# A change to a kernel

A Trainium2 kernel in raw Bass. Each change is traced through the code before it is run; then its result is given, and at the end why.

## The inputs

From the reference program:

~~~python
D_MODEL = 1024
BATCH = 1
SEQ = 512
DEPTH = 1
SSM_HEADS = 16
SSM_HEAD_DIM = 64
SSM_WIDTH = SSM_HEADS * SSM_HEAD_DIM
SSM_GROUPS = 2
SSM_STATE = 128
CONV_WIDTH = 4
CHUNK = 128
CONV_DIM = SSM_WIDTH + 2 * SSM_GROUPS * SSM_STATE
ATT_HEADS = 16
ATT_HEAD_DIM = 64
ATT_WIDTH = ATT_HEADS * ATT_HEAD_DIM
Q_BLOCK = 128
MIX_WIDTH = SSM_WIDTH + ATT_WIDTH
D_FF = 4 * D_MODEL
SPLITS = [SSM_WIDTH,
          SSM_WIDTH + CONV_DIM,
          SSM_WIDTH + CONV_DIM + SSM_HEADS,
          SSM_WIDTH + CONV_DIM + SSM_HEADS + ATT_WIDTH,
          SSM_WIDTH + CONV_DIM + SSM_HEADS + 2 * ATT_WIDTH,
          SSM_WIDTH + CONV_DIM + SSM_HEADS + 3 * ATT_WIDTH]
IN_COLS = SPLITS[-1] + ATT_HEADS
DEEPNORM_ALPHA = (2.0 * DEPTH) ** 0.25
DEEPNORM_BETA = (8.0 * DEPTH) ** -0.25
LN_EPS = 1e-5
RMS_EPS = 1e-5
CHUNK_2 = 64
N_PREV_CHUNKS = 8
BAND = N_PREV_CHUNKS + 1
D_MIX = D_MODEL
HEAD_DIM = 64
ATTN_WIDTH = D_MIX // 2
N_ATTN_HEADS = ATTN_WIDTH // HEAD_DIM
CONV_K = 3
def setup_inputs(seed=0):
    out = dict(first_inputs(seed))
    for name, value in second_inputs(seed + 1).items():
        if name != "x":
            out[name + "_2"] = value
    return out
def setup_inputs(seed=0):
    import zlib
    import numpy as np
    out = dict(_drawn_inputs(seed))
    spreads = {}
    factors = {'b_ada': 2.808,
     'conv_b': 8.0,
     'ssm_norm_w': 2.728,
     'ln1_b': 4.015,
     'ln2_b': 4.179,
     'q_norm_g_2': 8.0,
     'k_norm_g_2': 8.0,
     'rel_bias_2': 8.0}
    for name, (base, spread) in spreads.items():
        noise = np.random.default_rng([zlib.crc32(name.encode()), seed]).standard_normal(out[name].shape)
        drawn = base * np.exp(spread * noise) if base else spread * noise
        out[name] = __import__('jax').numpy.asarray(drawn.astype(out[name].dtype))
    for name, factor in factors.items():
        out[name] = (out[name] * factor).astype(out[name].dtype)
    return out
~~~

## The kernel

This version passes the check below. Parts that the changes do not touch are left out, as marked.

~~~python
from contextlib import ExitStack
import numpy as np
import concourse.bass as bass
from concourse import mybir
F32 = mybir.dt.float32
F32R = mybir.dt.float32r
ALU = mybir.AluOpType
ACT = mybir.ActivationFunctionType
AX = mybir.AxisListType.X
P = 128
S = 512
D = 1024
TB = S // P
KT = D // P
SSM_W, SSM_H, HD, ST = 1024, 16, 64, 128
# ... lines 16 to 20 left out
C_Q = C_DT + SSM_H
# ... lines 22 to 34 left out
U_XBC = 1
DT_W = 64
U_Z = U_XBC + 6
U_QK = U_Z + 4
# ... lines 39 to 102 left out
def build(nc, x, c, w_ada, b_ada, w_in, conv_w, conv_b, dt_bias, a_log, d_skip, ssm_norm_w, f_bias,
# ... lines 104 to 106 left out
    with ExitStack() as ctx:
# ... lines 108 to 184 left out
        dsk = sb("dsk", [P, SSM_H])
        dta = tmp[:, 0].rearrange("p (a b) -> p a b", a=8)
        ex2 = sb("ex", [P, 2, 3, SSM_H])
# ... lines 188 to 205 left out
        z_lo = sem("z_lo")
# ... lines 207 to 226 left out
        bc_sub, bc_exp, score_made = sem("bc_sub"), sem("bc_exp"), sem("score_made")
# ... lines 228 to 298 left out
        def _(sp):
# ... lines 300 to 357 left out
            four_rows(U_Z, w_in_v, 0, C_Z)
# ... lines 359 to 402 left out
        def _(pool):
# ... lines 404 to 451 left out
                    ins = pool.tensor_tensor(w_lo[:, u0 % 2, cols], raw[:, u0 % 2, cols], w_hi[:, u0 % 2, cols].bitcast(F32), ALU.subtract)
                    ins.then_inc(lo_part if part < 3 else w_lo_made, 1)
            def lo(u0, i=0, per=0, parts=None, turn=None):
                pool.wait_ge(w_hi_made, at(i, per, u0 + 1))
                for part in range(4):
                    if part == 2 and turn is not None:
                        for t in range(2):
                            ln_root(turn, t)
                    cols = slice(512 * part, 512 * part + 512)
                    if part and parts:
                        last.then_inc(parts, 1)
                    last = pool.tensor_tensor(w_lo[:, u0 % 2, cols], raw[:, u0 % 2, cols], w_hi[:, u0 % 2, cols].bitcast(F32), ALU.subtract)
                last.then_inc(w_lo_made, 1)
            def save_rows():
                pool.wait_ge(scanned, 5)
                pool.dma_start(acs_d, dtf[0:16, 1, :]).then_inc(acs_out, 16)
                hi_part, rest = dtf[32:48, 3, :], dtf[32:48, 4, :]
                pool.wait_ge(w_lo_made, U_XBC + 5)
                pool.tensor_copy(hi_part.bitcast(F32R), dtf[32:48, 1, :]).then_inc(cum_hi, 1)
                pool.wait_ge(cum_hi, 1)
                pool.tensor_tensor(rest.bitcast(F32R), dtf[32:48, 1, :], hi_part, ALU.subtract).then_inc(cum_hi, 1)
                pool.wait_ge(cum_hi, 2)
                pool.dma_start(ncum_d[0], hi_part.bitcast(F32R)).then_inc(cum_out, 16)
                pool.dma_start(ncum_d[1], rest.bitcast(F32R)).then_inc(cum_out, 16)
            def cum_rows(pair):
                if pair >= 2:
                    pool.wait_ge(s_mm, 2 * pair)
                for half in range(2):
                    hc, _ = k_pair(pair, half)
                    o = HD - HD * half
                    pool.dma_start(hc[o:o + 2], ncum_d[:, 2 * pair + half, :]).then_inc(cum_in[pair % 2], 16)
            def constant_halves():
                pool.wait_ge(ada_sum, 4)
                pool.wait_ge(xs_made, 10)
                pool.wait_ge(cb_done, 2)
                pool.wait_ge(w_lo_made, U_QK)
                for half in range(2):
                    for n in range(2):
                        one = ones[other(half), :].unsqueeze(1).broadcast_to([HD, TB, P])
                        pool.tensor_copy(q_pair(n, half)[1][other(half)].rearrange("p (a b) -> p a b", a=TB), one).then_inc(ones_set, 1)
                        pool.wait_ge(ones_set, 2 * half + n + 1)
                        pool.tensor_scalar(k_pair(n, half)[0][other(half)].rearrange("p (a b) -> p a b", a=TB), one, 0.0, None, ALU.mult)                            .then_inc(zeros_set, 1)
                        pool.wait_ge(zeros_set, 2 * half + n + 1)
            def load_row(n, src):
                pool.dma_start(row[:, n], bass.AP(src.tensor, 0, [[0, P], [1, D]])).then_inc(rows_in, 16)
            def relative():
                pool.wait_ge(rel_raw, 16)
                pool.wait_ge(w_lo_made, U_QK1 + 2)
                pool.memset(rel_row[32:32 + H2, 0:P], 0.0).then_inc(ext_made, 1)
                pool.wait_ge(ext_made, 1)
                link(pool.tensor_scalar(rel_row[0:H2, 0:255], rel_row[0:H2, 0:255], rel_row[0:H2, 255:256], None, ALU.subtract))
                pool.memset(rel_row[0:H2, 255:256], 0.0).then_inc(ext_made, 1)
                pool.wait_ge(ext_made, 2)
                pool.dma_start(ext_d[:, 1:NREL], rel_row[0:H2, 0:256]).then_inc(ext_out, 16)
                pool.dma_start(ext_d[:, NREL:NREL + P], rel_row[32:32 + H2, 0:P]).then_inc(ext_out, 16)
            def pool_weights():
                link(pool.memset(poolw[:], 0.0))
                for g in range(4):
                    po = HD * (g % 2)
                    pool.dma_start(poolw[po:po + HD, g // 2, po:po + HD], pool_w_2[0, g]).then_inc(pool_in, 16)
            def relative_tiles():
                pool.wait_ge(ext_out, 32)
                pool.wait_ge(sum_made, 8)
                for n in range(2):
                    pool.dma_start(relt[:, n], bass.AP(ext_d.tensor, 1 + CLIP * n, [[1, P], [512, H2], [1, P]]))\
                        .then_inc(rel_in, 16)
            def relative_mask():
                pool.wait_ge(rel_in, 32)
                pool.memset(relt[0:64, 0, :, 0:64], NEG).then_inc(rel_made, 1)
            constants()
            pool.wait_ge(dt_hi_made, 1)
            pool.tensor_tensor(dt_lo, dt_raw, dt_hi.bitcast(F32), ALU.subtract).then_inc(dt_made, 1)
            for part in range(4):
                if part % 2 == 0:
                    pool.wait_ge(w_hi_made, 1 + part // 2)
                cols = slice(512 * part, 512 * part + 512)
                ins = pool.tensor_tensor(w_lo[:, U_XBC % 2, cols], raw[:, U_XBC % 2, cols], w_hi[:, U_XBC % 2, cols].bitcast(F32), ALU.subtract)
                ins.then_inc(x0_lo if part < 2 else w_lo_made, 1)
            for u in range(U_XBC + 1, U_XBC + 5):
                lo(u)
# ... lines 532 to 538 stand in the diff
                if u == U_V:
                    pool.wait_ge(cum_out, 32)
                    cum_rows(0)
                    cum_rows(1)
            rms_root(0, RMS_EPS)
            def add_squares(pair):
                pool.wait_ge(square_made, pair + 1)
                if pair == 1:
                    ins = pool.tensor_tensor(square_sum, tmp[:, 0], tmp[:, 1], ALU.add)
                else:
                    pool.wait_ge(square_added, pair - 1)
                    ins = pool.tensor_tensor(square_sum, square_sum, tmp[:, pair % 2], ALU.add)
                ins.then_inc(square_added, 1)
            for u in range(U_QK1, U_WO1 + 4):
                if u == U_WO1 + 2:
                    for pair in range(1, 4):
                        add_squares(pair)
                lo(u)
                if u == U_QK1 + 1:
                    relative()
                if U_QK1 + 1 <= u < U_WO1 + 1:
                    cum_rows(u - U_QK1 + 1)
            for pair in range(4, KT):
                add_squares(pair)
            pool.wait_ge(o_made, 16)
            pool.dma_start(xre, x_v).then_inc(xre_in, 16)
            lo(U_WO2)
            lo(U_WO2 + 1)
            rms_root(1, RMS_EPS)
            lo(U_WO2 + 2)
            load_row(1, ln1_g)
            load_row(2, ln1_b)
            pool_weights()
            lo(U_WO2 + 3)
            lo(U_WO2 + 4, turn=0)
            for t in range(2, TB):
                ln_root(0, t)
            both_parts(U_FF1 + 1)
            pool.memset(yacc, 0.0).then_inc(acc0, 1)
            def feed_forward(u0, n_last):
                with pool.Fori(0, QUARTERS - 1) as i:
                    for b in range(8):
                        lo(u0 + b + 2, i, 8)
                for b in range(n_last):
                    lo(u0 + 8 * (QUARTERS - 1) + b + 2)
            relative_tiles()
            feed_forward(U_FF1, 6)
            lo(U_QKV2, turn=1)
            for t in range(2, TB):
                ln_root(1, t)
            load_row(1, ln2_g)
            load_row(2, ln2_b)
            pool.wait_ge(a_lo_made, T_N2 + 4)
            both_parts(U_QKV2 + 1)
            relative_mask()
            lo(U_QKV2 + 2)
            lo(U_QKV2 + 3)
            rms_root(2, EPS2)
            lo(U_QKV2 + 4)
            head_root(0, 0)
            lo(U_QKV2 + 5)
            head_root(0, 1)
            lo(U_CP)
            for half in range(2):
                head_root(1, half)
            def short_conv(n):
                z, y, part = cp[:, 2 + n], cp[:, 4 + n], view(1536, S)
                pool.wait_ge(cp_read, 5 + n)
                link(pool.tensor_tensor(z, z, y, ALU.mult))
                link(pool.tensor_scalar(y, z, v1[:, V_CW2 + 4 + n:V_CW2 + 5 + n], None, ALU.mult))
                for lag in (1, 2):
                    w = v1[:, V_CW2 + 4 - 2 * lag + n:V_CW2 + 5 - 2 * lag + n]
                    link(pool.tensor_scalar(part[:, lag:], z[:, 0:S - lag], w, None, ALU.mult))
                    link(pool.tensor_tensor(y[:, lag:], y[:, lag:], part[:, lag:], ALU.add))
            def gate_conv(n):
                pool.wait_ge(cp_read, 7 + n)
                pool.wait_ge(a_lo_made, T_MIX + 2 + n)
                pool.tensor_tensor(tmp[:, 0], cp[:, 4 + n], cp[:, n], ALU.mult).then_inc(tile_made, 1)
            for u in range(U_CP + 1, U_WO3):
                lo(u)
# ... lines 619 to 621 left out
            lo(U_WO3)
            gate_conv(1)
            for u in range(U_WO3 + 1, U_FF2 + 2):
                lo(u)
# ... lines 626 to 630 left out
        def _(act):
# ... lines 632 to 730 left out
            def small_vectors():
# ... lines 732 to 746 left out
                act.dma_start(dsk[:, :], bass.AP(d_skip.tensor, 0, [[0, P], [1, SSM_H]])).then_inc(small_in, 16)
# ... lines 748 to 774 left out
            def read_z(d):
                for n in (2 * d, 2 * d + 1):
                    act.wait_ge(ticks, 2 * U_Z + 2 * d + 2)
# ... lines 778 to 816 left out
            hi(U_Z + 2, late=1)
            small_decays(2)
            hi(U_Z + 3)
# ... lines 820 to 1001 left out
        def _(dve):
# ... lines 1003 to 1146 left out
                if part == 0:
                    dve.wait_ge(small_in, 64)
                    dve.wait_ge(consts, 7)
                    dve.wait_ge(a_col, 1)
                    link(dve.tensor_scalar(col64[0:16, 3:4], col64[0:16, 3:4], -1.0, None, ALU.mult))
                    dve.wait_ge(ticks, 2)
                    dve.tensor_scalar(W[0], bank[0][0:64, :], col64[:, 0:1], col64[:, 1:2], ALU.add, ALU.mult).then_inc(evac[0], 4)
                    dve.wait_ge(evac[0], 4)
                    dve.scalar_tensor_tensor(W[1], W[0], -1.0, W[0], ALU.mult, ALU.max).then_inc(dtf_abs, 1)
                elif part == 1:
                    dve.wait_ge(dtf_exp, 1)
                    link(dve.tensor_scalar(W[3], W[2], 2.0, None, ALU.add))
                    link(dve.reciprocal(W[3], W[3]))
                    link(dve.tensor_tensor(W[3], W[2], W[3], ALU.mult))
                    link(dve.tensor_tensor(W[4], W[3], W[3], ALU.mult))
                    link(dve.tensor_scalar(W[5], W[4], 1.0 / 19, None, ALU.mult))
                    for n in range(17, 9, -2):
                        link(dve.scalar_tensor_tensor(W[5], W[5], 1.0 / n, W[4], ALU.add, ALU.mult))
                else:
                    for n in range(9, 1, -2):
                        link(dve.scalar_tensor_tensor(W[5], W[5], 1.0 / n, W[4], ALU.add, ALU.mult))
                    link(dve.scalar_tensor_tensor(W[5], W[5], 1.0, W[3], ALU.add, ALU.mult))
                    link(dve.tensor_scalar(W[0], W[0], 0.0, None, ALU.max))
                    link(dve.scalar_tensor_tensor(W[0], W[5], 2.0, W[0], ALU.mult, ALU.add))
                    link(dve.tensor_scalar(W[2], W[0], col64[:, 3:4], None, ALU.mult))
                    for ch in range(TB):
                        cols = slice(ch * P, ch * P + P)
                        dve.tensor_tensor_scan(dtf[0:16, 1, cols], ones[0:16, :], dtf[0:16, 2, cols], 0.0,
                                               ALU.mult, ALU.add).then_inc(scanned, 1)
                    dve.tensor_tensor_scan(dtf[32:48, 1, :], ones[32:48, 0:1].broadcast_to([16, S]), dtf[32:48, 2, :], 0.0,
                                           ALU.mult, ALU.add).then_inc(scanned, 1)
            def convolve(n):
                q = XBC_ORDER[n]
                dve.wait_ge(tap_made, n + 1)
                for lag in (1, 2, 3):
                    w = V_CONVW + (3 - lag) * CT + q
                    ins = dve.scalar_tensor_tensor(xbc[:, q, lag:], bank[XBC_BANK[n % 4]][:, 0:S - lag], v0[:, w:w + 1],
                                                   xbc[:, q, lag:], ALU.mult, ALU.add)
                    if lag < 3:
                        link(ins)
                    else:
                        ins.then_inc(evac[0], 1)
            def by_head(ap):
                return ap.rearrange("p (h d) -> p h d", d=HD)
            def per_head(ap):
                return ap.unsqueeze(2).broadcast_to([P, SSM_H, HD])
            def copy_dta():
                dve.wait_ge(dta_t, 1)
                dve.tensor_copy(dta[:].rearrange("p a b -> p (a b)"), bank[4][:]).then_inc(dta_made, 1)
                dve.wait_ge(dta_made, 1)
            def mask_cb():
                for b in range(2):
                    dve.wait_ge(cb_done, b + 1)
                    dve.tensor_tensor(cbm[:, 2 * b:2 * b + 2].rearrange("p a (g l) -> p (a g) l", g=2),
                                      bank[6 + b][:].rearrange("p (a l) -> p a l", a=4),
                                      keep.unsqueeze(1).broadcast_to([P, 4, P]), ALU.mult).then_inc(cb_evac, 1)
            def ssd():
                dve.wait_ge(cum_out, 32)
                def decay_in(ch):
                    b, acs = bc[:, ch % 2], dta[:, 4 + ch, 0:16]
                    dve.wait_ge(bc_in[ch % 2], 16 * (ch // 2 + 1))
                    if ch >= 2:
                        dve.wait_ge(prev_made, 2 * ch - 2)
                    dve.tensor_tensor(ex2[:, ch % 2, 2], b[:, :, P - 1], acs, ALU.subtract).then_inc(ex_in, 1)
                    dve.wait_ge(ex_made, 3 * ch + 3)
                    link(dve.tensor_tensor(b, b, acs.unsqueeze(2).broadcast_to([P, SSM_H, P]), ALU.subtract))
                    dve.tensor_scalar(b, b, 0.0, None, ALU.min).then_inc(bc_sub, 1)
                def inputs(ch):
                    dve.wait_ge(xs_made, 7 + ch)
                    if ch:
                        dve.wait_ge(y_mm, ch)
                    dve.tensor_tensor(by_head(xc), by_head(xs[:, ch]), per_head(dta[:, ch, 0:16]), ALU.mult).then_inc(xc_made, 1)
                    dve.wait_ge(xc_made, ch + 1)
                    if ch < TB - 1:
                        dve.tensor_tensor(by_head(xd), by_head(xc), per_head(ex2[:, ch % 2, 2]), ALU.mult).then_inc(xd_made, 1)
                decay_in(0)
                inputs(0)
                dve.wait_ge(cb_evac, 2)
                for ch in range(TB):
                    e, yc = ex2[:, ch % 2], xs[:, ch]
# ... lines 1227 to 1233 stand in the diff
                    dve.wait_ge(y_mm, ch + 1)
                    if ch:
                        for g in range(2):
                            part = slice(512 * g, 512 * g + 512)
                            d = e[:, 0, 8 * g:8 * g + 8].unsqueeze(2).broadcast_to([P, 8, HD])
                            ins = dve.tensor_tensor(by_head(off[:, part]), by_head(bank[2 + g][:]), d, ALU.mult)
                        link(ins)
                        link(dve.tensor_tensor(yc, off, yc, ALU.add))
                    for g in range(2):
                        part = slice(512 * g, 512 * g + 512)
                        dve.tensor_tensor(yc[:, part], bank[g][:], yc[:, part], ALU.add).then_inc(y_made, 1)
                    if ch < TB - 1:
                        if ch:
                            link(dve.tensor_tensor(by_head(prev), by_head(prev), per_head(e[:, 1]), ALU.mult))
                        for g in range(2):
                            part = slice(512 * g, 512 * g + 512)
                            if ch:
                                dve.tensor_tensor(prev[:, part], bank[4 + g][:], prev[:, part], ALU.add).then_inc(prev_made, 1)
                            else:
                                dve.tensor_copy(prev[:, part], bank[4 + g][:]).then_inc(prev_made, 1)
                        dve.wait_ge(prev_made, 2 * ch + 2)
                        inputs(ch + 1)
                dve.wait_ge(y_made, 2 * TB)
                for t in range(TB):
                    dve.wait_ge(z_read, 5 + t)
                    dve.tensor_tensor(xs[:, t], xs[:, t], zs[:, t], ALU.mult).then_inc(yz_made, 1)
            def split_lo(n, b):
                for half in range(2):
                    rows_ = own(half)
                    dve.wait_ge(qk_hi, 4 * n + 2 * half + 2)
                    if n % 2:
                        hc, lh = k_pair(n // 2, half)
                        dve.tensor_tensor(lh[rows_], bank[b][rows_, :], hc[rows_].bitcast(F32), ALU.subtract).then_inc(qk_lo, 1)
                    else:
                        hh, l1 = q_pair(n // 2, half)
                        dve.scalar_tensor_tensor(l1[rows_], bank[b][rows_, :], HD ** -0.5, hh[rows_].bitcast(F32),
                                                 ALU.mult, ALU.subtract).then_inc(qk_lo, 1)
            def fox_maxima(h):
                dve.wait_ge(s_mm, h + 1)
                if h == 14:
                    dve.wait_ge(col_mm, 4 + N_LATE)
                    link(dve.tensor_tensor(mod[:, 16:48], bank[6][:, ADA_COL:ADA_COL + 32], v0[:, V_BADA + 16:V_BADA + 48], ALU.add))
                for b, o, n in ((4, 256, 2), (6, 128, 1), (5, 384, 1)):
                    diagonal = bank[b][:, o:o + n * P].rearrange("p (a k) -> p a k", a=n)
                    last = dve.tensor_tensor(diagonal, diagonal, hide.unsqueeze(1).broadcast_to([P, n, P]), ALU.add)
                link(last)
                maxima(h, lambda q: bank[SB[q][0]][:, SB[q][1]:SB[q][1] + (q + 1) * P])
            def mix_lo(j):
                dve.wait_ge(a_hi_made, T_MIX + j + 1)
                dve.tensor_tensor(a_lo[1][:, MIX_K[j]], tmp[:, 0], a_hi[1][:, MIX_K[j]].bitcast(F32), ALU.subtract).then_inc(a_lo_made, 1)
            def pool_counts():
                cnt = pinv[:, 1]
                link(dve.tensor_tensor_scan(cnt, ones[:, 0:16], ones[:, 0:16], 0.0, ALU.mult, ALU.add))
                for n, po, w in ((0, 0, 2), (0, 64, 4), (1, 0, 8), (1, 64, 16)):
                    link(dve.tensor_scalar(pinv[po:po + 64, n], cnt[po:po + 64, :], float(w), None, ALU.min))
                link(dve.reciprocal(pinv[:].rearrange("p a b -> p (a b)"), pinv[:].rearrange("p a b -> p (a b)")))
            def window_sums(n):
                src, at_ = cp[:, 6 + n], 0
                for lag in (1, 2) if n == 0 else (1, 2, 4, 8):
                    dst = cp[:, at_]
                    link(dve.tensor_copy(dst[:, 0:lag], src[:, 0:lag]))
                    link(dve.tensor_tensor(dst[:, lag:], src[:, lag:], src[:, 0:S - lag], ALU.add))
                    src, at_ = dst, 1 - at_
            def pooling(n):
                u = cp[:, 6 + n]
                for po, place, w in ((0, 0, 2 if n == 0 else 8), (64, 1, 4 if n == 0 else 16)):
                    h = slice(po, po + 64)
                    link(dve.tensor_tensor(cp[h, place, 0:16], cp[h, place, 0:16], pinv[h, n], ALU.mult))
                    link(dve.tensor_tensor(u[h, 0:16], cp[h, place, 0:16], u[h, 0:16], ALU.subtract))
                    ins = dve.scalar_tensor_tensor(u[h, 16:], cp[h, place, 16:], 1.0 / w, u[h, 16:], ALU.mult, ALU.subtract)
                    if po:
                        ins.then_inc(m_made, 1)
                        dve.wait_ge(m_made, n + 1)
                    else:
                        link(ins)
            def read_pool(n):
                dve.wait_ge(m_mm, n + 1)
                dve.wait_ge(a_lo_made, T_MIX + n)
                dve.tensor_scalar(tmp[:, 0], bank[CP_BANKS[n]][:], v1[:, V_PS + n:V_PS + n + 1], None, ALU.mult).then_inc(tile_made, 1)
            def head_norm():
# ... lines 1314 to 1494 left out
        def _(pe):
# ... lines 1496 to 1663 left out
            def values(h, pT, v):
                pe.wait_ge(pt_made, 3 * h + 3)
                blocks = pT.rearrange("p (b n) -> p b n", n=P)
                for k in range(TB):
                    if k == 0:
                        pe.matmul(value_out(0), v(k), blocks[:, 0:7:6], start=True, stop=False)
                        pe.matmul(value_out(1), v(k), blocks[:, 1:4:2], start=True, stop=False)
                    else:
                        last = pe.matmul(value_out(0)[:, 1], v(k), blocks[:, 6 + k], start=False, stop=k == 3)
                        if k == 1:
                            pe.matmul(value_out(1), v(k), blocks[:, 2:5:2], start=False, stop=False)
                        elif k == 2:
                            pe.matmul(value_out(1)[:, 1], v(k), blocks[:, 5], start=False, stop=True)
                last.then_inc(o_mm, 1)
            def g_row(col, b):
                for half in range(2):
                    for k in range(4):
                        m = col + 4 * half + k
                        last = pe.matmul(bank[b + half][:, k * P:k * P + P], mod[:, m:m + 1].broadcast_to([P, P]), ident[:],
                                         start=True, stop=True)
                    last.then_inc(g_mm, 1)
            pe.wait_ge(consts, 1)
            pe.wait_ge(c_in, 16)
            pe.transpose(bank[7][:, 0:P], c_rows, ident[:]).then_inc(c_t, 1)
            pe.wait_ge(consts, 7)
            pe.wait_ge(vecs_in, 16 * 17)
            pe.wait_ge(c_made, 1)
            for n in range(2):
                last = pe.transpose(bank[7][:, P * n:P * n + P], vec_in[:, n, :], ident[:])
            last.then_inc(vecs_t, 1)
            pe.wait_ge(vecs_made, 1)
            for n in range(4):
                pe.wait_ge(ada_sum, n + 1)
                sum_columns(tmp[:, n % 2], 7, 256 + 4 * n, 4, col_mm)
            pe.wait_ge(x_in, 16)
            turn(xtok, KT - 1)
            pe.wait_ge(mod_made, 1)
            turn(xtok, 1, KT - 1)
            pe.wait_ge(dt_made, 1)
            for m in range(KT + 2):
                if m in (1, 3):
                    pe.wait_ge(x0_lo, 1 + m // 2)
                elif m in (5, 7):
                    pe.wait_ge(w_lo_made, m // 2 - 1)
                if m < KT:
                    pe.wait_ge(a_lo_made, T_H + m + 1)
                    last = three(bank[0][0:DT_W, :], dt_hi[:, m], dt_lo[:, m], a_hi[0][:, m], a_lo[0][:, m], m == 0, m == KT - 1)
                    if m in (3, 7):
                        last.then_inc(ticks, 1)
                for n in range(2):
                    if 0 <= m - 1 - n < KT:
                        last = column_step(U_XBC, n, 0, bank[XBC_BANK[n]][:], m - 1 - n)
                        if m - 1 - n == KT - 1:
                            last.then_inc(ticks, 1)
            def turn_xs(m):
                b = XS_ORDER[m]
                pe.wait_ge(conv_act, 2 if b >= 8 else 12 if b % 2 else 8)
                if m >= 2:
                    pe.wait_ge(xs_made, m - 1)
                for k in range(4):
                    if b < 8:
                        src = xbc[:, 4 * (b % 2) + k, P * (b // 2):P * (b // 2) + P]
                    else:
                        t, g = 2 * (b - 8) + k // 2, k % 2
                        src = xbc[:, 8 + g, P * t:P * t + P]
                    last = pe.transpose(bank[XS_BANKS[m % 2]][:, P * k:P * k + P], src, ident[:])
                last.then_inc(xs_t, 1)
            def products():
                pe.wait_ge(conv_act, 4)
                for b in range(2):
                    for k in range(4):
                        t, g = 2 * b + k // 2, k % 2
                        part = slice(P * t, P * t + P)
                        last = pe.matmul(bank[6 + b][:, P * k:P * k + P], xbc[:, 8 + g, part], xbc[:, 10 + g, part], start=True, stop=True)
                    last.then_inc(cb_done, 1)
            def turn_dta():
                pe.wait_ge(scanned, 5)
                pe.wait_ge(xs_made, 2)
                for b in range(8):
                    last = pe.transpose(bank[4][:, 64 * b:64 * b + 64], dtf[0:64, b // 4, P * (b % 4):P * (b % 4) + P], ident[0:64, 0:64])
# ... lines 1744 to 1758 stand in the diff
                        last = three(bank[6 + n % 2][:], a_hi[0][:, kk, a], a_lo[0][:, kk, a],
                                     w_hi[:, u % 2, w], w_lo[:, u % 2, w], kk == 0, kk == KT - 1)
                last.then_inc(ticks, 1)
            def ssd_chunk(ch):
                if ch < TB - 1:
                    pe.wait_ge(xd_made, ch + 1)
                    if ch:
                        pe.wait_ge(prev_made, 2 * ch)
                    for g in range(2):
                        last = pe.matmul(bank[4 + g][:], btok[:, ch, g, :], xd[:, 512 * g:512 * g + 512], start=True, stop=True)
                    last.then_inc(st_mm, 1)
                if ch:
                    pe.wait_ge(prev_made, 2 * ch)
                    pe.wait_ge(y_made, 2 * ch)
                    for g in range(2):
                        pe.matmul(bank[2 + g][:], xbc[:, 10 + g, P * ch:P * ch + P], prev[:, 512 * g:512 * g + 512],
                                  start=True, stop=True)
# ... lines 1776 to 1781 stand in the diff
            for n in range(2, CT):
                if n >= 3:
                    pe.wait_ge(evac[0], 4 * N_XBC[0] + n - 3)
                column_tile(U_XBC + n // 2, n % 2, 0, bank[XBC_BANK[n % 4]][:])
                if n == 5:
                    turn_xs(0)
                    turn_xs(1)
                elif n == 6:
                    products()
                elif n == 8:
                    turn_dta()
                elif n == 10:
                    pe.wait_ge(dta_made, 1)
                    turn_xs(2)
                    turn_xs(3)
            turn_xs(4)
            turn_xs(5)
            pe.wait_ge(cb_evac, 2)
            z_half(0, 0)
            for m in range(6, 10):
                turn_xs(m)
            z_half(0, 1)
            pe.wait_ge(xs_made, 10)
            ssd_chunk(0)
            for ch in range(1, TB):
                z_half(ch, 0)
                z_half(ch, 1)
                ssd_chunk(ch)
            def v_half(d, b):
                u = U_V + 2 + b
                pe.wait_ge(w_lo_made, u + 1)
                for n in range(2):
                    for k in range(4):
                        t, w, kk = 2 * (d - 2) + n, slice(512 * k, 512 * k + 512), 4 * b + k
                        a = slice(P * t, P * t + P)
                        last = three(bank[V_BANKS[d - 2][n]][:], a_hi[0][:, kk, a], a_lo[0][:, kk, a],
                                     w_hi[:, u % 2, w], w_lo[:, u % 2, w], kk == 0, kk == KT - 1)
                last.then_inc(ticks, 1)
            def fox_scores(h):
                pair, half = h // 2, h % 2
                if half == 0:
                    pe.wait_ge(cum_in[pair % 2], 32 * (pair // 2 + 1))
                    pe.wait_ge(qk_lo, 4 * pair + 4)
                hh, l1 = q_pair(pair, half)
                hc, lh = k_pair(pair, half)
                for q in range(TB):
                    b, o = SB[q]
                    rows_, n = slice(P * q, P * q + P), (q + 1) * P
                    pe.matmul(bank[b][:, o:o + n], hh[:, rows_], lh[:, 0:n], start=True, stop=False)
                    last = pe.matmul(bank[b][:, o:o + n], l1[:, rows_], hc[:, 0:n], start=False, stop=True)
                last.then_inc(s_mm, 1)
            for j in range(4):
                pe.wait_ge(z_read, 7 + min(j, 1))
                if j >= 2:
                    pe.wait_ge(qk_lo, 2 * j - 2)
                    pe.wait_ge(yz_made, 4)
                    if j == 3:
                        pe.wait_ge(a_lo_made, T_SSM + 2)
                    turn(xs, 4, 4 * (j - 2), SSM_BANKS)
                column_tile(U_QK + j // 2, j % 2, 0, bank[6 + j % 2][:])
            pe.wait_ge(a_lo_made, T_SSM + 8)
            row_half(U_V, 0, 0, 0, 0, True, False)
            pe.wait_ge(qk_lo, 8)
            late_columns(0)
            row_half(U_V, 1, 0, 0, 4, False, True)
            late_columns(1)
            pe.wait_ge(evac[0], 4 * N_V[0] + 2)
            v_half(2, 0)
            late_columns(2)
            pe.wait_ge(evac[0], 4 * (N_V[0] + 1))
            v_half(3, 0)
            late_columns(3)
            for s in range(18):
                if s == 2:
                    pe.wait_ge(evac[1], 4 * N_V[1] + 4)
                if s >= 2:
                    probs_t(s - 2, prob)
                if s < 2:
                    v_half(2 + s, 1)
                elif s < 14:
# ... lines 1862 to 2037 left out
~~~

## The check

Each version is built for the chip and then run in the instruction-level simulator with its race detector on. The run must end, and the outputs must be finite and agree with the reference within bounds. A version can fail by a data race, a semaphore race, a deadlock, NaN or inf, wrong values, a read of memory that it has not written, or a refusal by the build. The simulator fills memory that was never written with NaN and refuses most reads of bytes that still belong to an earlier tile. The race detector takes semaphore waits and drains, with what follows from them, as order. Queue order serves between TensorE's matmuls and transposes, except in the row-tile case below; on another engine it does not order a compute instruction's write after an earlier compute instruction's read, whatever the distance. It also counts as data races, when nothing orders them, two engines on one PSUM bank and 32-partition quadrant, reads included; two matmuls from different row tiles of one tiling mode into one bank and quadrant; and two Pool instructions in which different Q7 cores both read or both write the same 16 partitions, the cores being counted from each operand's start partition. A wait on an engine's compute instruction covers its earlier compute instructions. Most reads of SBUF or PSUM bytes last written under another tensor's name are refused, padding included.

## Change 1, to the kernel above

~~~diff
--- before.py
+++ after.py
@@ -532,7 +532,7 @@
             save_rows()
             lo(U_XBC + 5)
             for u in range(U_Z, U_QK):
-                lo(u, parts=z_lo if u == U_Z + 1 else None)
+                lo(u, parts=z_lo if u in (U_Z + 1, U_Z + 3) else None)
             constant_halves()
             for u in range(U_QK, U_V + 4):
                 lo(u)
@@ -1227,7 +1227,11 @@
                     dve.wait_ge(bc_exp, ch + 1)
                     b4 = bc[:, ch % 2].rearrange("p (g e) l -> p g e l", g=2)
                     c4 = cbm[:, ch].rearrange("p (g l) -> p g l", g=2).unsqueeze(2).broadcast_to([P, 2, 8, P])
-                    dve.tensor_tensor(b4, b4, c4, ALU.mult).then_inc(score_made, 1)
+                    if ch < TB - 1:
+                        dve.tensor_tensor(b4, b4, c4, ALU.mult).then_inc(score_made, 1)
+                    else:
+                        for g in range(2):
+                            dve.tensor_tensor(b4[:, g], b4[:, g], c4[:, g], ALU.mult).then_inc(score_made, 1)
                     if ch < TB - 1:
                         decay_in(ch + 1)
                     link(dve.tensor_tensor(by_head(yc), by_head(yc), per_head(dsk[:]), ALU.mult))
@@ -1744,15 +1748,15 @@
                 last.then_inc(dta_t, 1)
             def z_half(d, b):
                 u = U_Z + 2 * (d // 2) + b
-                if (d, b) != (0, 1):
+                if (d, b) not in ((0, 1), (2, 1)):
                     pe.wait_ge(w_lo_made, u + 1)
                 for n in (2 * d, 2 * d + 1):
                     if b == 0 and d:
                         pe.wait_ge(z_read, n - 1)
                     for k in range(4):
-                        if (d, b, n) == (0, 1, 0):
+                        if (d, b, n) in ((0, 1, 0), (2, 1, 4)):
                             if k < 3:
-                                pe.wait_ge(z_lo, k + 1)
+                                pe.wait_ge(z_lo, 3 * (d // 2) + k + 1)
                             else:
                                 pe.wait_ge(w_lo_made, u + 1)
                         a, w, kk = slice(P * (n % 4), P * (n % 4) + P), slice(512 * k, 512 * k + 512), 4 * b + k
@@ -1776,6 +1780,8 @@
                 pe.wait_ge(xc_made, ch + 1)
                 pe.wait_ge(score_made, ch + 1)
                 for h in range(SSM_H):
+                    if ch == TB - 1 and h == SSM_H // 2:
+                        pe.wait_ge(score_made, ch + 2)
                     last = pe.matmul(bank[h // 8][:, HD * (h % 8):HD * (h % 8) + HD], bc[:, ch % 2, h, :],
                                      xc[:, HD * h:HD * h + HD], start=True, stop=True)
                 last.then_inc(y_mm, 1)
~~~

### Trace

1. Hunks in order.
- Pool, line 535: `lo(u, parts=...)` also passes `z_lo` for U_Z + 3. It touches semaphore `z_lo` only.
- DVE, line 1230: for ch = 3 the multiply of `bc[:, 1]` by `cbm[:, 3]` becomes two instructions, each with a `score_made` increment.
- PE, `z_half`: (2, 1) loses the leading `w_lo_made` wait and gets per-part waits on `z_lo`, at n = 4.
- PE, `ssd_chunk`: one more `score_made` wait at ch = 3, h = 8.

2. Pool increments. U_XBC = 1, so U_Z = 7 and U_QK = 11. The loop runs u = 7, 8, 9, 10, and `parts` is set for 8 and 10. In `lo`, `if part and parts: last.then_inc(parts, 1)` fires at part 1, 2 and 3, each time on the preceding part's instruction. Parts 0, 1 and 2 therefore signal `z_lo`, and part 3 signals `w_lo_made`. Unit 8 brings `z_lo` to 3 and unit 10 brings it to 6. No Pool instruction gets two increments. `w_lo_made` still gains one per unit, so U_QK and later counts do not move.

3. PE waits. `u = U_Z + 2 * (d // 2) + b` gives u = 8 for (0, 1) and u = 10 for (2, 1). For d = 2 the n values are 4 and 5, so the tuple (2, 1, 4) is hit on the first n. The thresholds `3 * (d // 2) + k + 1` are 4, 5 and 6 for k = 0, 1, 2; k = 3 waits for `w_lo_made` at 11. For d = 0 they stay 1, 2, 3. Part k covers columns 512k to 512k+511, exactly the slice `w` that step k reads. Value 4 can only be unit 10's part 0, because unit 8 gives just three increments. At n = 5 there is no wait, but n = 4 has already passed all four on the same queue. (1, 1) and (3, 1) keep their leading waits, at 9 and 11.

4. Does the dropped wait also order the `w_hi` reads? At k = 0, `three` reads `w_hi[:, 0, w]`, written by ACT. Pool's `pool.wait_ge(w_hi_made, at(i, per, u0 + 1))` stands before part 0, so `z_lo` = 4 follows from `w_hi_made` at 11, the whole unit. The body of `hi` is left out, but the Pool's own subtraction already takes all four parts from that one wait. The order reaches PE through Pool's increment, so the read of `w_hi` is covered.

5. Could Pool overwrite `w_lo` slot 0 while PE still reads unit 8? Unit 10 uses slot 0, last read in `z_half(1, 1)`. The Pool write is held by the unchanged `w_hi_made` wait, and the change makes no Pool write earlier. While PE reads part 0 of slot 0, Pool writes parts 1 to 3 at other columns. The next write into that slot is unit 12, behind `w_hi_made` 13. The tick count per half is unchanged, `last.then_inc(ticks, 1)`, and each tick still follows its matmuls.

6. Can PE block on the new waits? Pool reaches unit 10 after `save_rows` and units 6 to 9, the same place from which it previously supplied `w_lo_made` 11. The `z_lo` increments come before that one. Nothing Pool needs for parts 0 to 2 is beyond what it needs for part 3, so this adds no cycle.

7. PSUM in `z_half(2, 1)`: bank 6 for n = 4, bank 7 for n = 5, accumulating kk = 4 to 7 onto kk = 0 to 3 from (2, 0). Only the waits changed. The banks were freed for unit (2, 0) by `z_read` at n - 1 = 3 and 4, and ACT's read for d = 2 waits for ticks 2·7 + 4 + 2 = 20. Starting (2, 1) earlier does not touch a bank whose previous reader is unfinished.

8. DVE split. `b4` is [P, 2, 8, P], from `bc[:, ch % 2]` as (g e). `b4[:, g]` is [P, 8, P], heads 8g to 8g+7. `c4` is [P, 2, 8, P] with a zero step on the third dim; `c4[:, g]` is [P, 8, P] of group g. Together the two products name the same elements with the same factors as one did. Operands stay in SBUF, fp32, from partition 0, and have fewer dims than before. The halves are disjoint, so no same-engine dependence arises between them, and both follow `bc_exp` at 4.

9. `score_made` counts. ch = 0, 1, 2 give 1, 2, 3. ch = 3 gives 4 after g = 0 and 5 after g = 1. PE at ch = 3 waits for `ch + 1` = 4, then runs h = 0 to 7, reading `bc[:, 1, 0:8]`. At h = 8 it waits for `ch + 2` = 5 and reads heads 8 to 15. Is 8 the group boundary? SSM_H // 2 = 8 and e runs over 8, so it is. For ch < 3 the single increment covers all 16 heads.

10. Bank conflict at ch = 3: PE writes bank 0 (h < 8) while DVE multiplies the second half. That multiply touches only SBUF. DVE's next PSUM reads, banks 2 and 3 for `off`, then 0 and 1, are behind `dve.wait_ge(y_mm, ch + 1)`, which is the last matmul's increment. Earlier reads of banks 0 and 1 are closed by `pe.wait_ge(y_made, 2 * ch)` = 6. The `xc` operand has its `xc_made` wait at 4.

11. Progress: DVE's second half has no wait before it, and DVE asks for `y_mm` 4 only after both increments. PE's wait for 5 is therefore always met.

12. Does another engine use `score_made` or `z_lo`? A waiter on `score_made` at 4 meaning the whole product would now be early. The printed lines show only PE as waiter on either. Reloads of `bc` for ch = 2 and 3 concern values below 4. Waiters in SP and ACT, if any, stand in lines left out, and no printed line shows one.

13. Are two increments in succession from one engine sound for the thresholds? The Trainium skill gives VectorE as strict FIFO, and each increment fires on its own instruction's completion. For Pool, it states that an instruction completes when all eight cores are done, with its writes landed; PE waits on each producing instruction's semaphore.

14. Weighing. Counts, slices and group boundary agree at first, middle and last trips. The riskiest new access is PE's k = 0 read of `w_hi` and `w_lo` for unit 10; it is closed by `pe.wait_ge(z_lo, 3 * (d // 2) + k + 1)` with Pool's `w_hi_made` wait before it. What remains is an unseen waiter on `score_made`. The forecast is a pass.

Verdict before the run: it passes the check (chance of passing: 90 in 100).

### Result

The version passed the check. It also gave the right result on a Trainium2 chip.

## Why change 1 passed

A near version deadlocked:

~~~text
DeadlockException: Deadlock detected!
simulate(): machine quiescent with 61 timeline(s) still parked — deadlock:
  core 0 I-1223: parked on SemWait { wait: SyncWait { sync_type: semaphore, id: 108, ant_name: Some("ticks"), wait_mode: sem_ge_imm, wait_value: Some(18), wait_reg: None }, receive_overhead_ns: 8 }
  core 0 I-2916: parked on SemWait { wait: SyncWait { sync_type: semaphore, id: 168, ant_name: Some("y_mm"), wait_mode: sem_ge_imm, wait_value: Some(2), wait_reg: None }, receive_overhead_ns: 7 }
[cut]
~~~

From that version to this one:

~~~diff
--- before.py
+++ after.py
@@ -1749,5 +1749,5 @@
             def z_half(d, b):
                 u = U_Z + 2 * (d // 2) + b
-                if b == 0:
+                if (d, b) not in ((0, 1), (2, 1)):
                     pe.wait_ge(w_lo_made, u + 1)
                 for n in (2 * d, 2 * d + 1):
@@ -1755,7 +1755,7 @@
                         pe.wait_ge(z_read, n - 1)
                     for k in range(4):
-                        if b == 1 and n == 2 * d:
+                        if (d, b, n) in ((0, 1, 0), (2, 1, 4)):
                             if k < 3:
-                                pe.wait_ge(z_lo, 3 * d + k + 1)
+                                pe.wait_ge(z_lo, 3 * (d // 2) + k + 1)
                             else:
                                 pe.wait_ge(w_lo_made, u + 1)
~~~

The easiest place to break was pairing each `z_lo` threshold with its unit. `z_half` uses `u = U_Z + 2 * (d // 2) + b`, so d = 0 and 1 share unit 8, and d = 2 and 3 share unit 10. Pool gives three `z_lo` increments in unit 8 and three in unit 10, six in all. In this version only (0, 1) and (2, 1) use them, through `pe.wait_ge(z_lo, 3 * (d // 2) + k + 1)`: 1 to 3, then 4 to 6. The halves (1, 1) and (3, 1) keep `w_lo_made` at 9 and 11.

The near version asked `3 * d + k + 1` for every d, so `z_half(1, 1)` wanted `z_lo` at 4, which only unit 10 supplies. That half produces tick 18, and `ssd_chunk(1)` behind it produces `y_mm` 2. The message shows waits parked on exactly these: likely ACT's wait for `ticks` at 18, and DVE's `dve.wait_ge(y_mm, ch + 1)` at ch = 1. Unit 10 likely hangs on ACT in turn, through `w_hi_made`; those ACT lines are left out. Even past that point, d = 2 and 3 would ask for 7 to 9 and 10 to 12, above the total of six.

The deciding rule comes from the code: a wait's threshold must be reachable before its waiter blocks the producer.

The trace in hindsight. Step 3 decided it: it paired 4 to 6 with unit 10 and noted the leading waits kept at 9 and 11. Step 2 supplied the count of six. Step 5 rests on left-out ACT lines for the reuse of slot 0, and step 4 on the body of `hi` for the moment `w_hi_made` rises; step 12 leaves unseen waiters on `score_made` and `z_lo` open. The pass shows no fault from any of these in the simulator, and the chip gave the right result in its run. Step 6 looked for a cycle on Pool's side only in general terms; the near version shows that the cycle lies in the choice of d, which step 3 had covered.

To carry over. When one wait on a weight unit is split into per-part waits, tabulate for every loop trip the unit it reads, the threshold it asks and the increments made by then. Where two trips share a unit, the threshold must follow the unit's index, not the trip's.
